# A change to a kernel

A Trainium2 kernel in Tile for eight cores. Each change is traced through the code before it is run; then its result is given, and at the end why.

## The inputs

From the reference program:

~~~python
D_MODEL = 1024
BATCH = 1
SEQ = 1024
DEPTH = 2
POOL_WINDOWS = (2, 4, 8, 16)
POOL_GROUP = D_MODEL // 8
POOL_WIDTH = POOL_GROUP * len(POOL_WINDOWS)
SSM_D_INNER = D_MODEL
SSM_HEAD_DIM = 64
SSM_HEADS = SSM_D_INNER // SSM_HEAD_DIM
SSM_GROUPS = 2
SSM_STATE = 128
SSM_CONV = 4
SSM_CHUNK = 128
SSM_CONV_DIM = SSM_D_INNER + 2 * SSM_GROUPS * SSM_STATE
EVEN_IN = POOL_WIDTH + SSM_D_INNER + SSM_CONV_DIM + SSM_HEADS
EVEN_MIX = POOL_WIDTH + SSM_D_INNER
FOX_HEADS = 8
FOX_HEAD_DIM = 64
FOX_WIDTH = FOX_HEADS * FOX_HEAD_DIM
MLA_HEADS = 8
MLA_NOPE = 64
MLA_ROPE = 32
MLA_V = 64
MLA_Q_RANK = 512
MLA_KV_RANK = 256
ROPE_THETA = 10000.0
ODD_IN = 3 * FOX_WIDTH + FOX_HEADS + MLA_Q_RANK + MLA_KV_RANK + MLA_ROPE
ODD_MIX = FOX_WIDTH + MLA_HEADS * MLA_V
ATTN_BLOCK = 128
D_FF = -(-8 * D_MODEL // (3 * 256)) * 256
DEEPNORM_ALPHA = (2 * DEPTH) ** 0.25
DEEPNORM_BETA = (8 * DEPTH) ** -0.25
N_EVEN = (DEPTH + 1) // 2
N_ODD = DEPTH // 2
LN_EPS = 1e-5
RMS_EPS = 1e-6
~~~

The reference program's inputs, by name, type and shape, before any split over the cores:

~~~text
x: bfloat16 [1, 1024, 1024]
even_w_in: bfloat16 [1, 1024, 3088]
pool_w: bfloat16 [1, 4, 128, 128]
pool_scale: bfloat16 [1, 512]
conv_w: bfloat16 [1, 4, 1536]
conv_b: bfloat16 [1, 1536]
dt_bias: bfloat16 [1, 16]
a_log: bfloat16 [1, 16]
d_skip: bfloat16 [1, 16]
ssm_norm_w: bfloat16 [1, 1024]
even_w_out: bfloat16 [1, 1536, 1024]
odd_w_in: bfloat16 [1, 1024, 2344]
fgate_b: bfloat16 [1, 8]
q_norm_w: bfloat16 [1, 512]
w_uq: bfloat16 [1, 512, 768]
kv_norm_w: bfloat16 [1, 256]
w_ukv: bfloat16 [1, 256, 1024]
odd_w_out: bfloat16 [1, 1024, 1024]
ffn_w_gate: bfloat16 [2, 1024, 2816]
ffn_w_up: bfloat16 [2, 1024, 2816]
ffn_w_down: bfloat16 [2, 2816, 1024]
ln_mix_g: bfloat16 [2, 1024]
ln_mix_b: bfloat16 [2, 1024]
ln_ffn_g: bfloat16 [2, 1024]
ln_ffn_b: bfloat16 [2, 1024]
~~~

## The kernel

This version passes the check below. Parts that the changes do not touch are left out, as marked.

~~~python
from contextlib import ExitStack
import numpy as np
import ml_dtypes
import concourse.bass as bass
from concourse import mybir
BF = mybir.dt.bfloat16
H = mybir.dt.float16
F32 = mybir.dt.float32
ACT = mybir.ActivationFunctionType
OP = mybir.AluOpType
AX = mybir.AxisListType
ALPHA = float((2 * 2) ** 0.25)
G8 = [list(range(8))]
LN_EPS = 1e-5
RMS_EPS = 1e-6
BIG = -1.0e30
INFLIGHT = 3
NLOC = 6
def input_shard_spec():
    return {}
def _consts():
    b16 = ml_dtypes.bfloat16
# ... lines 23 to 25 left out
    tri = (i[:, None] <= i[None, :]).astype(np.float32)
# ... lines 27 to 34 left out
    band = np.zeros((2, 144, 4, 128), np.float32)
# ... lines 36 to 51 left out
def kernel(tc, ins, outs):
# ... lines 53 to 55 left out
    dr = {k: nc.inline_tensor(v, name="cst_" + k) for k, v in cst.items()}
    pid = nc.sync.partition_id()
    V, S, P, PE = nc.vector, nc.scalar, nc.gpsimd, nc.tensor
# ... lines 59 to 65 left out
    ):
        xbig = cm.tile([128, 8192], H, name="xbig")
        hr = [cm.tile([128, 8, 128], H, name="hr%d" % j) for j in range(2)]
        yo = cm.tile([128, 8, 128], H, name="yo")
        rdt = cm.tile([128, 8, 4], F32, name="rdt")
        rlf = cm.tile([128, 8, 1], F32, name="rlf")
# ... lines 72 to 79 left out
        free_sems = list(cc.sems)
        def exchange(*parts, mode="rearrange"):
            done = []
            for d, s_, pat in parts:
                sem = free_sems.pop(0)
                done.append((sem, cc.remote_dma_broadcast_einops(d, s_, remote_sem=sem, **{mode: pat}), d))
            trig = cc.triggers[-1]
            for sem, n, d in done:
                cc.wait_inc(sem, n, acquire=[d])
            return trig
        sb_even = tc.sbuf_pool(name="even", bufs=1)
        sb = sb_even.__enter__()
        def bank(shape=(128, 512), dt=F32, p=ppa):
            return p.tile(list(shape), dt, name="bank", tag="bank")
        def bankb(shape=(128, 512), dt=F32):
            return bank(shape, dt, ppb)
        wdma = []
        gate = [None]
        def wdep(inst):
            if len(wdma) >= INFLIGHT:
                tc.add_manual_dep(inst.ins, wdma[-INFLIGHT].ins.name,
                                  mybir.DependencyInfo(mybir.DependencyClass.Sync, mybir.DependencyReason.DATA),
                                  reason="bounded weight stream")
            if gate[0] is not None:
                tc.add_manual_dep(inst.ins, gate[0].ins.name,
                                  mybir.DependencyInfo(mybir.DependencyClass.Sync, mybir.DependencyReason.DATA),
                                  reason="weight stream held behind an exchange")
                gate[0] = None
            wdma.append(inst)
        def load_w(src, rows, c0, c1, r0=0, eng=None):
            n = c1 - c0 if isinstance(c0, int) else 256
            cols = slice(c0, c1) if isinstance(c0, int) else bass.ds(c0, n)
            t = wp.tile([128, rows, n], BF, name="w", tag="w")
            wdep((eng or nc.sync).dma_start(out=t[:], in_=src[r0 * 128:(r0 + rows) * 128, cols].rearrange("(k p) n -> p k n", p=128)))
            return t
        S.preload_act_table_set("natural_log_exp_and_others")
        W = ins["even_w_in"][0]
        w_c = load_w(W, 8, 2816, 3088, eng=nc.scalar)
        pk_ = cp.tile([128, 4, 128], BF, name="pk_")
        nc.scalar.dma_start(out=pk_[:], in_=dr["pk"][:, :].rearrange("p (a b) -> p a b", a=4))
        ident, trib, maskA, maskB = (pk_[:, j, :] for j in range(4))
        vec = cp.tile([32, 128], BF, name="vec")
        vcw = cp.tile([16, 128], BF, name="vcw")
        V.memset(vec[:], 0.0)
        V.memset(vcw[:], 0.0)
        mhalf = cp.tile([128, 1], F32, name="mhalf")
        V.memset(mhalf[:], -0.5)
        ones_b = cp.tile([128, 1], BF, name="ones_b")
        V.memset(ones_b[:], 1.0)
        ones_f = cp.tile([128, 128], F32, name="ones_f")
        V.memset(ones_f[:], 1.0)
        identh = cp.tile([128, 128], H, name="identh")
        V.tensor_copy(out=identh[:], in_=ident)
        tri = cp.tile([128, 128], F32, name="tri")
        V.tensor_copy(out=tri[:], in_=trib)
        xo = sb.tile([128, 1024], BF, name="xo")
        xh = sb.tile([16, 1024], BF, name="xh")
        x = ins["x"]
        nc.sync.dma_start(out=xo[:], in_=x[0, bass.ds(pid * 128, 128), :])
        w_b = load_w(W, 8, 2560, 2816)
        w_x = [load_w(W, 8, 1536, 1792)]
        cw, cb = ins["conv_w"][0], ins["conv_b"]
        grp = nc.s_assert_within(pid >> 2, 0, 1)
        offs = [pid * 128, grp * 128 + 1024, grp * 128 + 1280]
        for j in range(3):
# ... lines 145 to 147 left out
        dsk = cp.tile([128, 1], BF, name="dsk")
# ... lines 149 to 152 left out
        dtb = cp.tile([128, 16], BF, name="dtb")
        P.dma_start(out=dtb[:], in_=ins["dt_bias"][0:1, :].broadcast_to([128, 16]))
        alg = cp.tile([128, 16], BF, name="alg")
        P.dma_start(out=alg[:], in_=ins["a_log"][0:1, :].broadcast_to([128, 16]))
        sel = cp.tile([32, 16, 128], BF, name="sel")
        P.dma_start(out=sel[:], in_=dr["sel"][:, :].rearrange("p (a b) -> p a b", a=16))
        R_NW, R_PS, R_QN, R_KN = 0, 8, 12, 16
        def vrow(r, n, src):
            P.dma_start(out=vec[r:r + n, :], in_=src)
# ... lines 162 to 165 left out
        fgb = cp.tile([128, 8], BF, name="fgb")
        P.dma_start(out=fgb[:], in_=ins["fgate_b"][0:1, :].broadcast_to([128, 8]))
        w_fl = cp.tile([128, 8, 8], BF, name="w_fl")
        P.dma_start(out=w_fl[:], in_=ins["odd_w_in"][0][:, 1536:1544].rearrange("(k p) n -> p k n", p=128))
        def warm(n):
            wb = bank()
            for _ in range(n):
                PE.matmul(wb[:], ident, pk_[:], start=True, stop=True)
        xT = cm.tile([128, 8, 128], BF, name="xT0", tag="xT", bufs=2)
        xhT = cm.tile([128, 8, 16], BF, name="xhT")
        pb = bank([128, 8, 128], BF)
        for k in range(8):
            PE.transpose(pb[:, k, :], xo[:, k * 128:(k + 1) * 128], ident)
        V.tensor_copy(out=xT[:, 0:4, :], in_=pb[:, 0:4, :])
        S.copy(out=xT[:, 4:8, :], in_=pb[:, 4:8, :])
        sxbc = [sb.tile([128, 8, 128], H, name="sxbc%d" % j) for j in range(3)]
        pdt = bankb([128, 16])
        for k in range(8):
            PE.matmul(pdt[:], xT[:, k, :], w_c[:, k, 256:272], start=(k == 0), stop=(k == 7))
        sdt = sb.tile([128, 8, 4], F32, name="sdt")
        zt = sb.tile([128, 16], F32, name="zt")
        V.tensor_add(zt[:], pdt[:], dtb[:])
        za = sb.tile([128, 16], F32, name="za")
        V.scalar_tensor_tensor(out=za[:], in0=zt[:], scalar=-1.0, in1=zt[:], op0=OP.mult, op1=OP.max)
        S.activation(za[:], za[:], ACT.Exp, scale=-1.0)
        S.activation(za[:], za[:], ACT.Ln, bias=1.0)
        ea = sb.tile([128, 16], F32, name="ea")
        S.activation(ea[:], alg[:], ACT.Exp)
        V.scalar_tensor_tensor(out=sdt[:, :, 0:2], in0=zt[:].rearrange("p (s e) -> p s e", e=2), scalar=0.0,
                               in1=za[:].rearrange("p (s e) -> p s e", e=2), op0=OP.max, op1=OP.add)
        V.scalar_tensor_tensor(out=sdt[:, :, 2:4], in0=sdt[:, :, 0:2], scalar=-1.0,
                               in1=ea[:].rearrange("p (s e) -> p s e", e=2), op0=OP.mult, op1=OP.mult)
# ... lines 198 to 202 left out
        for m in (2, 3, 0, 1):
            typ, g = 1 + m // 2, m % 2
            eng = V.tensor_copy if g == 0 else S.copy
            eng(out=sxbc[typ][:, 4 * g:4 * g + 4, :], in_=pbc[:, m:m + 1, :].broadcast_to([128, 4, 128]))
        exchange(*[(cin[j], sxbc[j][:], "R p S t -> S p R t") for j in (1, 2)])
        pv_ = bankb([128, 16], BF)
        PE.transpose(pv_[:], vcw[:], pk_[0:16, 0, 0:16])
        colc = cp.tile([128, 16], F32, name="colc")
        V.tensor_copy(out=colc[:], in_=pv_[:])
        diag = cp.tile([128, 12, 128], BF, name="diag")
# ... lines 213 to 215 left out
        def in_x(m):
            for k in range(8):
                PE.matmul(pxs[m // 4][:, m % 4, :], w_x[m // 2][:, k, (m % 2) * 128:(m % 2) * 128 + 128], xT[:, k, :], start=(k == 0), stop=(k == 7))
        def evac_x(j):
            V.tensor_copy(out=sxbc[0][:, 4 * j:4 * j + 2, :], in_=pxs[j][:, 0:2, :])
            S.copy(out=sxbc[0][:, 4 * j + 2:4 * j + 4, :], in_=pxs[j][:, 2:4, :])
# ... lines 222 to 228 left out
        ah2 = sb.tile([128, 2, 16], BF, name="ah2")
        V.tensor_copy(out=ah2[:, 0, :], in_=pac[:])
# ... lines 231 to 233 left out
        ahl = sb.tile([32, 128], BF, name="ahl")
        V.tensor_copy(out=ahl[:], in_=pat[:])
        nahl = sb.tile([32, 128], BF, name="nahl")
        V.tensor_scalar(nahl[:], pat[:], -1.0, None, OP.mult)
        in_x(6)
        in_x(7)
        evac_x(1)
        gate[0] = exchange((cin[0], sxbc[0][:], "R p S t -> S p R t"))
        dtc = sb.tile([128, 16], F32, name="dtc")
        V.tensor_copy(out=dtc[:].rearrange("p (c h) -> p c h", h=2), in_=rdt[:, :, 0:2])
        dskf = cp.tile([128, 1], F32, name="dskf")
        V.tensor_copy(out=dskf[:], in_=dsk[:])
        E = sb.tile([128, 8, 2, 128], BF, name="E")
        ELf = sb.tile([128, 8, 2], F32, name="ELf")
        L = sb.tile([128, 8, 2, 128], BF, name="L")
# ... lines 249 to 260 left out
        dd = sb.tile([128, 16], F32, name="dd")
        V.tensor_tensor(dd[:].unsqueeze(2), dtc[:].unsqueeze(2), L[:].rearrange("p c h t -> p (c h) t")[:, :, 127:128], OP.mult)
        w_z += [load_w(W, 8, 512 + 256 * j, 768 + 256 * j) for j in range(1, 4)]
        nc.sync.dma_start(out=xh[:], in_=x[0, bass.ds(((pid + 7) % 8) * 128 + 112, 16), :])
        w_u = [load_w(W, 4, 0, 512, 4 * j) for j in range(2)]
        band = cp.tile([128, 4, 128], BF, name="band")
        bandh = cp.tile([16, 4, 128], BF, name="bandh")
        fst = nc.s_assert_within((pid + 7) >> 3, 0, 1)
        nc.sync.dma_start(out=band[:], in_=dr["band"][bass.ds(fst, 1), 0:128, :].rearrange("o p (g t) -> (o p) g t", g=4))
        nc.sync.dma_start(out=bandh[:], in_=dr["band"][bass.ds(fst, 1), 128:144, :].rearrange("o p (g t) -> (o p) g t", g=4))
        poolw = cp.tile([128, 4, 128], BF, name="poolw")
        nc.sync.dma_start(out=poolw[:], in_=ins["pool_w"][0].rearrange("g c d -> c g d"))
        wo = [load_w(ins["even_w_out"][0], 2, 0, 1024, 2 * j) for j in range(6)]
        rope = cp.tile([128, 32], F32, name="rope")
        nc.sync.dma_start(out=rope[:], in_=dr["rope"][bass.ds(pid * 128, 128), :])
        cv = [sb.tile([128, 1024], H, name="cv%d" % j) for j in range(3)]
# ... lines 277 to 288 left out
        Bt = sb.tile([128, 8, 128], BF, name="Bt", tag="sxbc1")
        xdt = sb.tile([128, 8, 2, 64], BF, name="xdt")
        xdd = sb.tile([128, 8, 2, 64], BF, name="xdd", tag="sxbc2")
        xsT = sb.tile([128, 8, 128], BF, name="xsT")
        cbm = sb.tile([128, 8, 128], BF, name="cbm")
        M = sb.tile([128, 8, 2, 128], BF, name="M")
        Ce = sb.tile([128, 8, 2, 128], BF, name="Ce")
# ... lines 296 to 298 left out
        V.tensor_copy(out=Bt[:], in_=pt[:])
# ... lines 300 to 304 left out
        S.copy(out=xsT[:], in_=pt2[:])
# ... lines 306 to 310 left out
        for q in range(2):
# ... lines 312 to 315 left out
            S.copy(out=cbm[:, 4 * q:4 * q + 4, :], in_=pcb[:])
        def z_group(j):
            pz = bankb([128, 4, 128])
            for m in range(4):
                for k in range(8):
                    PE.matmul(pz[:, m, :], w_z[2 * j + m // 2][:, k, (m % 2) * 128:(m % 2) * 128 + 128], xT[:, k, :], start=(k == 0), stop=(k == 7))
            return pz
        def silu_z(j, pz):
            S.activation(sz[:, 4 * j:4 * j + 4, :], pz[:], ACT.Silu)
        def mmul(q):
            s_ = slice(4 * q, 4 * q + 4)
            V.tensor_tensor(M[:, s_, :, :], L[:, s_, :, :], cbm[:, s_, :].unsqueeze(2).broadcast_to([128, 4, 2, 128]), OP.mult)
        sz = sb.tile([128, 8, 128], H, name="sz")
        szw = sb.tile([128, 8, 128], H, name="szw")
        hst = [sb.tile([128, 2, 64], F32, name="hst%d" % c, tag="hst", bufs=2) for c in range(8)]
        hb = [sb.tile([128, 2, 64], BF, name="hb%d" % c) for c in range(8)]
        psts = []
        def states(q):
            pst = bank([128, 4, 2, 64])
            for i in range(4 - q):
                c = 4 * q + i
                PE.matmul(pst[:, i, :, :], Bt[:, c, :], xdd[:, c, :, :], start=True, stop=True)
            psts.append(pst)
        def step(c):
            if c == 0:
                V.tensor_copy(out=hst[1][:], in_=psts[0][:, 0, :, :])
            else:
                for h in range(2):
                    V.scalar_tensor_tensor(out=hst[c + 1][:, h, :], in0=hst[c][:, h, :], scalar=ELf[:, c, h:h + 1],
                                           in1=psts[c // 4][:, c % 4, h, :], op0=OP.mult, op1=OP.add)
            S.copy(out=hb[c + 1][:], in_=hst[c + 1][:])
        ysrc = sb.tile([128, 8, 128], H, name="ysrc", tag="sxbc0")
        def y_out(q):
            py = bank([128, 4, 128])
            for i in range(4):
                c = 4 * q + i
                for h in range(2):
                    o = py[64 * h:64 * h + 64, i, :]
                    if c > 0:
                        PE.matmul(o, hb[c][:, h, :], Ce[:, c, h, :], start=True, stop=False)
                    PE.matmul(o, xdt[:, c, h, :], M[:, c, h, :], start=(c == 0), stop=True)
            V.scalar_tensor_tensor(out=ysrc[:, 4 * q:4 * q + 4, :].rearrange("p a t -> p (a t)"),
                                   in0=xs[:, 512 * q:512 * q + 512], scalar=dskf[:, 0:1],
                                   in1=py[:].rearrange("p a t -> p (a t)"), op0=OP.mult, op1=OP.add)
        pz0 = z_group(0)
        states(0)
# ... lines 362 to 364 left out
        for c in (1, 2, 3):
            step(c)
        silu_z(0, pz0)
        mmul(1)
        for c in (4, 5, 6):
            step(c)
        pz1 = z_group(1)
        silu_z(1, pz1)
        pu = bankb()
        for k in range(8):
            PE.matmul(pu[:], xT[:, k, :], w_u[k // 4][:, k % 4, :], start=(k == 0), stop=(k == 7))
        ut = sb.tile([128, 512], H, name="ut")
        S.copy(out=ut[:], in_=pu[:])
        y_out(0)
        y_out(1)
        yr = yo
        exchange((yr[:], ysrc[:], "R p S t -> S p R t"))
        pvb = bankb([128, 32], BF)
        PE.transpose(pvb[:], vec[:], pk_[0:32, 0, 0:32])
        col = cp.tile([128, 32], F32, name="col")
        V.tensor_copy(out=col[:], in_=pvb[:])
        P.tensor_tensor(szw[:], sz[:], col[:, R_NW:R_NW + 8].unsqueeze(2).broadcast_to([128, 8, 128]), OP.mult)
        pb2 = bankb([128, 8, 16], BF)
        for k in range(8):
            PE.transpose(pb2[:, k, :], xh[:, k * 128:(k + 1) * 128], pk_[0:16, 0, 0:16])
        V.tensor_copy(out=xhT[:], in_=pb2[:])
        puh = bankb([16, 512])
        for k in range(8):
            PE.matmul(puh[:], xhT[:, k, :], w_u[k // 4][:, k % 4, :], start=(k == 0), stop=(k == 7))
        uh = sb.tile([16, 512], H, name="uh")
        S.copy(out=uh[:], in_=puh[:])
        pd = bankb([128, 4, 128])
        for g in range(4):
            PE.matmul(pd[:, g, :], ut[:, g * 128:(g + 1) * 128], band[:, g, :], start=True, stop=False)
            PE.matmul(pd[:, g, :], uh[:, g * 128:(g + 1) * 128], bandh[:, g, :], start=False, stop=True)
        dT = sb.tile([128, 4, 128], H, name="dT")
        S.copy(out=dT[:], in_=pd[:])
        pyp = bankb([128, 4, 128])
        for g in range(4):
            PE.matmul(pyp[:, g, :], poolw[:, g, :], dT[:, g, :], start=True, stop=True)
        ypT = sb.tile([128, 4, 128], H, name="ypT")
        V.tensor_tensor(ypT[:], pyp[:], col[:, R_PS:R_PS + 4].unsqueeze(2).broadcast_to([128, 4, 128]), OP.mult)
        base = cm.tile([128, 1024], F32, name="base", tag="xr", bufs=2)
        for hf in range(2):
            pm = bankb()
            for g in range(4):
                PE.matmul(pm[:], ypT[:, g, :], wo[g // 2][:, g % 2, hf * 512:hf * 512 + 512], start=(g == 0), stop=(g == 3))
            V.scalar_tensor_tensor(out=base[:, hf * 512:hf * 512 + 512], in0=xo[:, hf * 512:hf * 512 + 512],
                                   scalar=ALPHA, in1=pm[:], op0=OP.mult, op1=OP.add)
        def rstd_of(dst, src, eps, scale=1.0):
            V.tensor_scalar(dst, src, scale, eps, OP.mult, OP.add)
            P.tensor_tensor(dst, dst, mhalf[:], OP.pow)
        def load_gb(g_row, b_row):
            rows = []
            for nm_, src_row in (("gb", g_row), ("bb", b_row)):
                t = cm.tile([128, 1024], H, name=nm_, tag="bcr", bufs=2)
                P.dma_start(out=t[:], in_=src_row.broadcast_to([128, 1024]))
                rows.append(t)
            return rows
        def ln_stats(st):
            mv = cm.tile([128, 2], F32, name="mv", bufs=2)
            V.bn_aggr(out=mv[:], in_=st[:].rearrange("p a b -> p (a b)"))
            rs = cm.tile([128, 1], F32, name="rs", bufs=2)
            rstd_of(rs[:], mv[:, 1:2], LN_EPS)
            return mv, rs
        def layer_norm(r, st, gb, bb):
            pbs = [bank([128, 4, 128], F32) for _ in range(2)]
            for c in range(8):
                PE.matmul(pbs[c // 4][:, c % 4, :], bb[:, c * 128:c * 128 + 128], identh[:], start=(c % 4 == 0), stop=False)
            warm(8)
            mv, rs = ln_stats(st)
            rg = cm.tile([128, 1024], H, name="rg")
            for hf in range(2):
                s_ = slice(hf * 512, hf * 512 + 512)
                V.tensor_tensor(rg[:, s_], r[:, s_], gb[:, s_], OP.mult)
            dg = cm.tile([128, 2, 128], H, name="dg")
            V.tensor_scalar(dg[:, 0, :], identh[:], rs[:, 0:1], None, OP.mult)
            nb = cm.tile([128, 1], F32, name="nb", bufs=2)
            V.scalar_tensor_tensor(out=nb[:], in0=mv[:, 0:1], scalar=-1.0, in1=rs[:], op0=OP.mult, op1=OP.mult)
            V.tensor_scalar(dg[:, 1, :], identh[:], nb[:, 0:1], None, OP.mult)
            xT = cm.tile([128, 8, 128], H, name="xT", tag="xT", bufs=2)
            for c in range(8):
                PE.matmul(pbs[c // 4][:, c % 4, :], rg[:, c * 128:c * 128 + 128], dg[:, 0, :], start=False, stop=False)
                PE.matmul(pbs[c // 4][:, c % 4, :], gb[:, c * 128:c * 128 + 128], dg[:, 1, :], start=False, stop=(c % 4 == 3))
            V.tensor_copy(out=xT[:, 0:4, :], in_=pbs[0][:])
            S.copy(out=xT[:, 4:8, :], in_=pbs[1][:])
            def residual():
                n = cm.tile([128, 1024], H, name="n")
                S.activation(n[:], r[:], ACT.Identity, scale=rs[:, 0:1], bias=nb[:, 0:1])
                xr = cm.tile([128, 1024], F32, name="xr", tag="xr", bufs=2)
                P.tensor_tensor(xr[:], n[:], gb[:], OP.mult)
                P.tensor_tensor(xr[:], xr[:], bb[:], OP.add)
                return xr
            return xT, residual
        def final_norm(r, st, gb, bb):
            mv, rs = ln_stats(st)
            nb = cm.tile([128, 1], F32, name="nb", bufs=2)
            V.scalar_tensor_tensor(out=nb[:], in0=mv[:, 0:1], scalar=-1.0, in1=rs[:], op0=OP.mult, op1=OP.mult)
            y = cm.tile([128, 1024], BF, name="y", tag="xr", bufs=2)
            n = cm.tile([128, 1024], H, name="n")
            S.activation(n[:, 512:], r[:, 512:], ACT.Identity, scale=rs[:, 0:1], bias=nb[:, 0:1])
            V.tensor_scalar(n[:, 0:512], r[:, 0:512], rs[:, 0:1], nb[:, 0:1], OP.mult, OP.add)
            for hf in range(2):
                s_ = slice(512 * hf, 512 * hf + 512)
                V.tensor_tensor(n[:, s_], n[:, s_], gb[:, s_], OP.mult)
                V.tensor_tensor(y[:, s_], n[:, s_], bb[:, s_], OP.add)
            return y
        def ffn(l, xT, residual):
            wgt, wup, wdn = ins["ffn_w_gate"][l], ins["ffn_w_up"][l], ins["ffn_w_down"][l]
            fp = tc.sbuf_pool(name="ffn%d" % l, bufs=1, reuse_waits="tile")
            fb = fp.__enter__()
            hs = [fb.tile([128, 8, 128], H, name="hs%d" % j) for j in range(2)]
            wl = [(load_w(wgt, 8, 256 * j, 256 * j + 256), load_w(wup, 8, 256 * j, 256 * j + 256)) for j in range(NLOC // 2)]
            off = pid * 256 + NLOC * 128
            wtp = (load_w(wgt, 8, off, None), load_w(wup, 8, off, None))
            wds = {f: load_w(wdn, 2, 0, 1024, f) for f in range(0, 8, 2)}
            gate[0] = exchange(*[(xa[j], xT[:, 4 * j:4 * j + 4, :], "R p k t -> S p R k t") for j in range(2)], mode="repeat")
            wds.update({f: load_w(wdn, 2, 0, 1024, f) for f in range(8, 22, 2)})
            xr = residual()
            nxt = load_gb(ins["ln_ffn_g"][l:l + 1, :], ins["ln_ffn_b"][l:l + 1, :])
            hT = cm.tile([128, NLOC, 128], H, name="hT")
            for j in range(NLOC // 2):
                wg, wu = wl[j]
                pg = bankb([128, 4, 128])
                for m in range(4):
                    w = wg if m < 2 else wu
                    for k in range(8):
                        PE.matmul(pg[:, m, :], w[:, k, (m % 2) * 128:(m % 2) * 128 + 128], xT[:, k, :], start=(k == 0), stop=(k == 7))
                sg = cm.tile([128, 512], H, name="sgt", bufs=2)
                sgv = sg[:, 0:256].rearrange("p (a t) -> p a t", a=2)
                S.activation(sgv, pg[:, 0:2, :], ACT.Silu)
                V.tensor_tensor(hT[:, 2 * j:2 * j + 2, :], sgv, pg[:, 2:4, :], OP.mult)
            pd = [bank(), bank()]
            def down(n_, f, lt, hf):
                PE.matmul(pd[hf][:], lt, wds[f - f % 2][:, f % 2, hf * 512:hf * 512 + 512], start=(n_ == 0), stop=(n_ == 21))
            for f in range(NLOC):
                for hf in range(2):
                    down(f, f, hT[:, f, :], hf)
            for m in range(2):
                for hf in range(2):
                    pg = [bank([128, 4, 128]), bankb([128, 4, 128])]
                    for k in range(8):
                        for i in range(2):
                            PE.matmul(pg[i][:], wtp[i][:, k, m * 128:m * 128 + 128], xa[k // 4][:, 4 * hf:4 * hf + 4, k % 4, :],
                                      start=(k == 0), stop=(k == 7))
                    sg = cm.tile([128, 512], H, name="sgt", bufs=2)
                    sgv = sg[:].rearrange("p (a t) -> p a t", a=4)
                    S.activation(sgv, pg[0][:], ACT.Silu)
                    V.tensor_tensor(hs[m][:, 4 * hf:4 * hf + 4, :], sgv, pg[1][:], OP.mult)
                exchange((hr[m][:], hs[m][:], "R p S t -> S p R t"))
            for R_ in range(8):
                for hf in range(2):
                    down(NLOC + R_, NLOC + 2 * R_, hr[0][:, R_, :], hf)
            for hf in range(2):
                for R_ in range(8):
                    down(NLOC + 8 + R_, NLOC + 2 * R_ + 1, hr[1][:, R_, :], hf)
            out_ = resid(pd, xr)
            fp.__exit__(None, None, None)
            return out_ + (nxt,)
        def resid(pd, xr, scale=None):
            r = cm.tile([128, 1024], H, name="r")
            st = cm.tile([128, 2, 6], F32, name="st", bufs=2)
            for hf in range(2):
                s_ = slice(hf * 512, hf * 512 + 512)
                if scale is None:
                    V.scalar_tensor_tensor(out=r[:, s_], in0=xr[:, s_], scalar=ALPHA, in1=pd[hf][:], op0=OP.mult, op1=OP.add)
                else:
                    V.scalar_tensor_tensor(out=r[:, s_], in0=pd[hf][:], scalar=scale, in1=xr[:, s_], op0=OP.mult, op1=OP.add)
                V.bn_stats(out=st[:, hf, :], in_=r[:, s_])
            return r, st
        gb0 = load_gb(ins["ln_mix_g"][0:1, :], ins["ln_mix_b"][0:1, :])
        y2 = sb.tile([128, 8, 128], H, name="y2")
        y1 = sb.tile([128, 8, 128], BF, name="y1")
        V.tensor_tensor(y2[:], yr[:], szw[:], OP.mult)
        V.tensor_tensor(y1[:], yr[:], sz[:], OP.mult)
        S.activation(y1[:], y1[:], ACT.Square)
        pd = [bank(), bank()]
        pss = bank([128, 1])
        for hf in range(2):
# ... lines 544 to 548 left out
        rsn = sb.tile([128, 1], F32, name="rsn")
        rstd_of(rsn[:], pss[:], RMS_EPS, 1.0 / 1024)
        r, st = resid(pd, base, rsn[:, 0:1])
        xT1, xr1 = layer_norm(r, st, *gb0)
        sb_even.__exit__(None, None, None)
        r, st, gb1 = ffn(0, xT1, xr1)
        xT2, res2 = layer_norm(r, st, *gb1)
        sb_odd = tc.sbuf_pool(name="odd", bufs=1, reuse_waits="tile")
        sb = sb_odd.__enter__()
        WO = ins["odd_w_in"][0]
# ... lines 559 to 565 left out
        sfx = sb.tile([128, 8, 196], BF, name="sfx")
        sml = sb.tile([128, 8, 258], H, name="sml")
# ... lines 568 to 570 left out
        DT = (BF, H)
        qTs = [sb.tile([128, 1024], DT[h], name="qT%d" % h) for h in range(2)]
        kTs = [sb.tile([128, 1024], DT[h], name="kT%d" % h) for h in range(2)]
# ... lines 574 to 586 left out
        slf = sb.tile([128, 8, 1], F32, name="slf")
        fz = sb.tile([128, 8], F32, name="fz")
        V.tensor_add(fz[:], pkv[:, 288:296], fgb[:])
        fa = sb.tile([128, 8], F32, name="fa")
        V.scalar_tensor_tensor(out=fa[:], in0=fz[:], scalar=-1.0, in1=fz[:], op0=OP.mult, op1=OP.max)
        S.activation(fa[:], fa[:], ACT.Exp, scale=-1.0)
        S.activation(fa[:], fa[:], ACT.Ln, bias=1.0)
        V.scalar_tensor_tensor(out=slf[:, :, 0], in0=fz[:], scalar=0.0, in1=fa[:], op0=OP.min, op1=OP.subtract)
        exchange((rlf[:], slf[:], "R p S e -> S p R e"))
        krf = sb.tile([128, 32], F32, name="krf")
        V.tensor_copy(out=krf[:], in_=pkv[:, 256:288])
        junk = sb.tile([128, 512], BF, name="junk")
        ssq = sb.tile([128, 2], F32, name="ssq")
        S.activation(junk[:, 0:256], pkv[:, 0:256], ACT.Square, scale=float(256 ** -0.5), accum_out=ssq[:, 1:2])
        S.activation(junk[:], pcq[:], ACT.Square, scale=float(512 ** -0.5), accum_out=ssq[:, 0:1])
        rsq = sb.tile([128, 2], F32, name="rsq")
        V.tensor_scalar(rsq[:], ssq[:], RMS_EPS, None, OP.add)
        P.tensor_tensor(rsq[:], rsq[:], mhalf[:].broadcast_to([128, 2]), OP.pow)
        kt_ = sb.tile([128, 64], F32, name="kt_")
        kro = sb.tile([128, 1, 32], BF, name="kro")
# ... lines 607 to 612 left out
        P.tensor_copy(out=sml[:, :, 160:192], in_=kro[:].broadcast_to([128, 8, 32]))
        cqn = sb.tile([128, 768], H, name="cqn")
        V.tensor_scalar(cqn[:, 0:512], pcq[:], rsq[:, 0:1], float(96 ** -0.5), OP.mult, OP.mult)
        V.tensor_scalar(cqn[:, 512:768], pkv[:, 0:256], rsq[:, 1:2], None, OP.mult)
        cqT = sb.tile([128, 6, 128], H, name="cqT")
        for j, w in enumerate((w_q, w_k, w_v)):
# ... lines 619 to 623 left out
            elif j == 1:
# ... lines 625 to 628 left out
                V.tensor_tensor(cqT[:], ptc[:], col[:, R_QN:R_QN + 6].unsqueeze(2).broadcast_to([128, 6, 128]), OP.mult)
            else:
                S.copy(out=sfx[:, :, 130:194], in_=pq[:])
        exchange((rfx, sfx[:], "R p S e -> S p R e"))
        qrf = sb.tile([128, 8, 32], F32, name="qrf")
# ... lines 634 to 647 left out
        rt = sb.tile([128, 8, 64], F32, name="rt")
# ... lines 649 to 652 left out
        V.tensor_tensor(sml[:, :, 64:80], rt[:, :, 0:16], rt[:, :, 16:32], OP.subtract)
        P.tensor_tensor(sml[:, :, 80:96], rt[:, :, 32:48], rt[:, :, 48:64], OP.add)
        gate[0] = exchange((rml, sml[:], "R p S e -> S p R e"))
        xr2 = res2()
        gb2 = load_gb(ins["ln_mix_g"][1:2, :], ins["ln_mix_b"][1:2, :])
        wout = []
        OW = ins["odd_w_out"][0]
        for j in range(4):
            t = wp.tile([128, 2, 1024], BF, name="w", tag="w")
            for hh in range(2):
                wdep(nc.sync.dma_start(out=t[64 * hh:64 * hh + 64, :, :],
                                       in_=OW[512 * hh + 128 * j:512 * hh + 128 * j + 128, :].rearrange("(r p) n -> p r n", p=64)))
            wout.append(t)
        lfx = sb.tile([128, 8], F32, name="lfx")
        V.memset(lfx[:, 0:1], 0.0)
        for c in range(1, 8):
            V.tensor_add(lfx[:, c:c + 1], lfx[:, c - 1:c], rlf[:, c - 1, :])
        pf = bank([128, 8])
        PE.matmul(pf[:], tri[:], rlf[:].rearrange("p r e -> p (r e)"), start=True, stop=False)
        PE.matmul(pf[:], ones_f[:], lfx[:], start=False, stop=True)
        fhl = sb.tile([128, 8, 2], BF, name="fhl")
        V.tensor_scalar(fhl[:, :, 0], pf[:], -1.0, None, OP.mult)
        V.scalar_tensor_tensor(out=fhl[:, :, 1], in0=pf[:], scalar=-1.0, in1=fhl[:, :, 0], op0=OP.mult, op1=OP.subtract)
        osrc = sb.tile([128, 8, 128], H, name="osrc")
        SRC, IDN, KR, V0 = (rfx, rml), (ident, identh[:]), (66, 96), (130, 192)
        mx = [sb.tile([128, 8, 2], F32, name="mx%d" % h) for h in range(2)]
        nm = [sb.tile([128, 8], F32, name="nm%d" % h) for h in range(2)]
        nhl = [sb.tile([128, 8, 2], DT[h], name="nhl%d" % h) for h in range(2)]
        PTs = [[sb.tile([128, 4 + 4 * c, 512], BF, name="PT%d%d" % (h, c)) for c in range(2)] for h in range(2)]
        def load_heads(h):
            dk, src = (64, 96)[h], SRC[h]
            if h == 0:
                V.tensor_copy(out=rfx[:, :, 128:130], in_=fhl[:])
            pk, pq = bank([128, 8, 128], DT[h]), bank([128, 8, 128], DT[h])
            for c in range(8):
                PE.transpose(pk[0:KR[h], c, :], src[:, c, dk:dk + KR[h]], IDN[h])
            for c in range(8):
                PE.transpose(pq[0:dk, c, :], src[:, c, 0:dk], IDN[h])
            S.copy(out=kTs[h][0:KR[h], :], in_=pk[0:KR[h], :, :].rearrange("p c t -> p (c t)"))
            V.tensor_copy(out=qTs[h][0:dk, :], in_=pq[0:dk, :, :].rearrange("p c t -> p (c t)"))
        def pass1(h, i, c):
            n = min(512, (i + 1) * 128 - c * 512)
            p1 = bankb()
            dg = (c == i // 4)
            PE.matmul(p1[:, 0:n], qTs[h][0:KR[h], i * 128:i * 128 + 128], kTs[h][0:KR[h], c * 512:c * 512 + n], start=True, stop=not dg)
            if dg:
                PE.matmul(p1[:, n - 128:n], ident, maskA, start=False, stop=True)
            V.reduce_max(out=mx[h][:, i, c:c + 1], in_=p1[:, 0:n], axis=AX.X)
        def neg_max(h, c):
            s_ = slice(4 * c, 4 * c + 4)
            if c:
                V.tensor_tensor(mx[h][:, s_, 0], mx[h][:, s_, 0], mx[h][:, s_, 1], OP.max)
            V.tensor_scalar(nhl[h][:, s_, 0], mx[h][:, s_, 0], -1.0, None, OP.mult)
            V.scalar_tensor_tensor(out=nhl[h][:, s_, 1], in0=mx[h][:, s_, 0], scalar=-1.0, in1=nhl[h][:, s_, 0], op0=OP.mult, op1=OP.subtract)
        def aug(h, c):
            pm = bank([128, 4, 128], DT[h])
            for ii in range(4):
                PE.transpose(pm[96:98, ii, :], nhl[h][:, 4 * c + ii, :], IDN[h], tile_position=(0, 96))
            S.copy(out=qTs[h][96:98, 512 * c:512 * c + 512], in_=pm[96:98, :, :].rearrange("p c t -> p (c t)"))
        def pass2(h, c, j):
            qs = max(j * 128, c * 512)
            n = (c + 1) * 512 - qs
            dg = (j * 128 >= c * 512)
            p2 = bank()
            PE.matmul(p2[:, 0:n], kTs[h][0:98, j * 128:j * 128 + 128], qTs[h][0:98, qs:qs + n], start=True, stop=not dg)
            if dg:
                PE.matmul(p2[:, 0:128], ident, maskB, start=False, stop=True)
            S.activation(PTs[h][c][:, j, qs - 512 * c:512], p2[:, 0:n], ACT.Exp)
        def pv(h, c):
            po = bank([128, 4, 128])
            for ii in range(4):
                i = 4 * c + ii
                for j in range(i + 1):
                    PE.matmul(po[:, ii, 0:65], PTs[h][c][:, j, ii * 128:ii * 128 + 128], SRC[h][:, j, V0[h]:V0[h] + 65], start=(j == 0), stop=(j == i))
            return po
        def norm(h, c, po):
            rc = sb.tile([128, 4, 1], F32, name="rc", bufs=2)
            V.reciprocal(rc[:], po[:, :, 64:65])
            V.tensor_tensor(osrc[:, 4 * c:4 * c + 4, 64 * h:64 * h + 64], po[:, :, 0:64], rc[:].broadcast_to([128, 4, 64]), OP.mult)
        late = [(i, c) for i in range(4, 8) for c in range(2)]
# ... lines 733 to 736 left out
        for j in range(3):
            pass1(0, *late[j])
        aug(0, 0)
        for j in range(4):
            pass2(0, 0, j)
            pass1(0, *late[3 + j])
        pass1(0, *late[7])
        neg_max(0, 1)
        po = pv(0, 0)
        load_heads(1)
        norm(0, 0, po)
        for i in range(3):
            pass1(1, i, 0)
        aug(0, 1)
        pass1(1, 3, 0)
        neg_max(1, 0)
        for j in range(8):
            pass2(0, 1, j)
            if j == 5:
                aug(1, 0)
            if 1 < j < 5:
                pass1(1, *late[j - 2])
        po = pv(0, 1)
        for j in range(4):
            pass2(1, 0, j)
            pass1(1, *late[3 + j])
        norm(0, 1, po)
        pass1(1, *late[7])
        neg_max(1, 1)
        po = pv(1, 0)
        aug(1, 1)
        norm(1, 0, po)
        for j in range(8):
            pass2(1, 1, j)
        norm(1, 1, pv(1, 1))
        orc = yo
        exchange((orc[:], osrc[:], "R p S e -> S p R e"))
        po = bank([128, 8, 128], H)
        oT = sb.tile([128, 8, 128], H, name="oT")
        for c in range(8):
            PE.transpose(po[:, c, :], orc[:, c, :], identh[:])
        V.tensor_copy(out=oT[:, 0:4, :], in_=po[:, 0:4, :])
        S.copy(out=oT[:, 4:8, :], in_=po[:, 4:8, :])
        pd = [bank(), bank()]
        for hf in range(2):
            for c in range(8):
                PE.matmul(pd[hf][:], oT[:, c, :], wout[c // 2][:, c % 2, hf * 512:hf * 512 + 512], start=(c == 0), stop=(c == 7))
        r, st = resid(pd, xr2)
        xT3, xr3 = layer_norm(r, st, *gb2)
        sb_odd.__exit__(None, None, None)
        r, st, (gb, bb) = ffn(1, xT3, xr3)
        y = final_norm(r, st, gb, bb)
        exchange(*[(yall[hf], y[:, 256 * hf:256 * hf + 256], "R p c -> S p R c") for hf in range(4)], mode="repeat")
        for hf in range(4):
# ... lines 791 to 793 left out
~~~

## The check

Each version is built for the chip and then run in the instruction-level simulator with its race detector on. The run must end, and the outputs must be finite and agree with the reference within bounds. A version can fail by a data race, a semaphore race, a deadlock, NaN or inf, wrong values, a read of memory that it has not written, or a refusal by the build. The simulator fills memory that was never written with NaN and refuses most reads of bytes that still belong to an earlier tile. Tile gives a tile its slot at its first write; tiles of one tag take their slots in the order in which the code first writes them, while other ready work may be reordered; a deadlock over slots is found when the kernel is built.

## Change 1, to the kernel above

~~~diff
--- before.py
+++ after.py
@@ -136,6 +136,12 @@
         xh = sb.tile([16, 1024], BF, name="xh")
         x = ins["x"]
         nc.sync.dma_start(out=xo[:], in_=x[0, bass.ds(pid * 128, 128), :])
+        nc.sync.dma_start(out=xh[:], in_=x[0, bass.ds(((pid + 7) % 8) * 128 + 112, 16), :])
+        band = cp.tile([128, 4, 128], BF, name="band")
+        bandh = cp.tile([16, 4, 128], BF, name="bandh")
+        fst = nc.s_assert_within((pid + 7) >> 3, 0, 1)
+        nc.sync.dma_start(out=band[:], in_=dr["band"][bass.ds(fst, 1), 0:128, :].rearrange("o p (g t) -> (o p) g t", g=4))
+        nc.sync.dma_start(out=bandh[:], in_=dr["band"][bass.ds(fst, 1), 128:144, :].rearrange("o p (g t) -> (o p) g t", g=4))
         w_b = load_w(W, 8, 2560, 2816)
         w_x = [load_w(W, 8, 1536, 1792)]
         cw, cb = ins["conv_w"][0], ins["conv_b"]
@@ -172,12 +178,19 @@
             for _ in range(n):
                 PE.matmul(wb[:], ident, pk_[:], start=True, stop=True)
         xT = cm.tile([128, 8, 128], BF, name="xT0", tag="xT", bufs=2)
-        xhT = cm.tile([128, 8, 16], BF, name="xhT")
         pb = bank([128, 8, 128], BF)
         for k in range(8):
             PE.transpose(pb[:, k, :], xo[:, k * 128:(k + 1) * 128], ident)
         V.tensor_copy(out=xT[:, 0:4, :], in_=pb[:, 0:4, :])
         S.copy(out=xT[:, 4:8, :], in_=pb[:, 4:8, :])
+        xp = sb.tile([128, 8, 4, 128], H, name="xp")
+        def pool_x(k, eng):
+            pq = bankb([128, 4, 128])
+            PE.matmul(pq[:], xo[:, k * 128:k * 128 + 128], band[:], start=True, stop=False)
+            PE.matmul(pq[:], xh[:, k * 128:k * 128 + 128], bandh[:], start=False, stop=True)
+            eng(out=xp[:, k, :, :], in_=pq[:])
+        pool_x(0, V.tensor_copy)
+        pool_x(1, V.tensor_copy)
         sxbc = [sb.tile([128, 8, 128], H, name="sxbc%d" % j) for j in range(3)]
         pdt = bankb([128, 16])
         for k in range(8):
@@ -205,6 +218,8 @@
             eng = V.tensor_copy if g == 0 else S.copy
             eng(out=sxbc[typ][:, 4 * g:4 * g + 4, :], in_=pbc[:, m:m + 1, :].broadcast_to([128, 4, 128]))
         exchange(*[(cin[j], sxbc[j][:], "R p S t -> S p R t") for j in (1, 2)])
+        pool_x(2, S.copy)
+        pool_x(3, S.copy)
         pv_ = bankb([128, 16], BF)
         PE.transpose(pv_[:], vcw[:], pk_[0:16, 0, 0:16])
         colc = cp.tile([128, 16], F32, name="colc")
@@ -235,6 +250,7 @@
         V.tensor_copy(out=ahl[:], in_=pat[:])
         nahl = sb.tile([32, 128], BF, name="nahl")
         V.tensor_scalar(nahl[:], pat[:], -1.0, None, OP.mult)
+        pool_x(4, S.copy)
         in_x(6)
         in_x(7)
         evac_x(1)
@@ -261,13 +277,7 @@
         dd = sb.tile([128, 16], F32, name="dd")
         V.tensor_tensor(dd[:].unsqueeze(2), dtc[:].unsqueeze(2), L[:].rearrange("p c h t -> p (c h) t")[:, :, 127:128], OP.mult)
         w_z += [load_w(W, 8, 512 + 256 * j, 768 + 256 * j) for j in range(1, 4)]
-        nc.sync.dma_start(out=xh[:], in_=x[0, bass.ds(((pid + 7) % 8) * 128 + 112, 16), :])
         w_u = [load_w(W, 4, 0, 512, 4 * j) for j in range(2)]
-        band = cp.tile([128, 4, 128], BF, name="band")
-        bandh = cp.tile([16, 4, 128], BF, name="bandh")
-        fst = nc.s_assert_within((pid + 7) >> 3, 0, 1)
-        nc.sync.dma_start(out=band[:], in_=dr["band"][bass.ds(fst, 1), 0:128, :].rearrange("o p (g t) -> (o p) g t", g=4))
-        nc.sync.dma_start(out=bandh[:], in_=dr["band"][bass.ds(fst, 1), 128:144, :].rearrange("o p (g t) -> (o p) g t", g=4))
         poolw = cp.tile([128, 4, 128], BF, name="poolw")
         nc.sync.dma_start(out=poolw[:], in_=ins["pool_w"][0].rearrange("g c d -> c g d"))
         wo = [load_w(ins["even_w_out"][0], 2, 0, 1024, 2 * j) for j in range(6)]
@@ -357,60 +367,52 @@
             V.scalar_tensor_tensor(out=ysrc[:, 4 * q:4 * q + 4, :].rearrange("p a t -> p (a t)"),
                                    in0=xs[:, 512 * q:512 * q + 512], scalar=dskf[:, 0:1],
                                    in1=py[:].rearrange("p a t -> p (a t)"), op0=OP.mult, op1=OP.add)
-        pz0 = z_group(0)
+        for k in (5, 6, 7):
+            pool_x(k, S.copy)
         states(0)
         states(1)
         step(0)
         mmul(0)
         for c in (1, 2, 3):
             step(c)
-        silu_z(0, pz0)
+        pz0 = z_group(0)
         mmul(1)
-        for c in (4, 5, 6):
-            step(c)
-        pz1 = z_group(1)
-        silu_z(1, pz1)
-        pu = bankb()
-        for k in range(8):
-            PE.matmul(pu[:], xT[:, k, :], w_u[k // 4][:, k % 4, :], start=(k == 0), stop=(k == 7))
-        ut = sb.tile([128, 512], H, name="ut")
-        S.copy(out=ut[:], in_=pu[:])
-        y_out(0)
-        y_out(1)
-        yr = yo
-        exchange((yr[:], ysrc[:], "R p S t -> S p R t"))
         pvb = bankb([128, 32], BF)
         PE.transpose(pvb[:], vec[:], pk_[0:32, 0, 0:32])
         col = cp.tile([128, 32], F32, name="col")
-        V.tensor_copy(out=col[:], in_=pvb[:])
-        P.tensor_tensor(szw[:], sz[:], col[:, R_NW:R_NW + 8].unsqueeze(2).broadcast_to([128, 8, 128]), OP.mult)
-        pb2 = bankb([128, 8, 16], BF)
-        for k in range(8):
-            PE.transpose(pb2[:, k, :], xh[:, k * 128:(k + 1) * 128], pk_[0:16, 0, 0:16])
-        V.tensor_copy(out=xhT[:], in_=pb2[:])
-        puh = bankb([16, 512])
-        for k in range(8):
-            PE.matmul(puh[:], xhT[:, k, :], w_u[k // 4][:, k % 4, :], start=(k == 0), stop=(k == 7))
-        uh = sb.tile([16, 512], H, name="uh")
-        S.copy(out=uh[:], in_=puh[:])
+        for c in (4, 5):
+            step(c)
+        silu_z(0, pz0)
+        step(6)
+        y_out(0)
         pd = bankb([128, 4, 128])
         for g in range(4):
-            PE.matmul(pd[:, g, :], ut[:, g * 128:(g + 1) * 128], band[:, g, :], start=True, stop=False)
-            PE.matmul(pd[:, g, :], uh[:, g * 128:(g + 1) * 128], bandh[:, g, :], start=False, stop=True)
+            for k in range(8):
+                PE.matmul(pd[:, g, :], w_u[k // 4][:, k % 4, g * 128:g * 128 + 128], xp[:, k, g, :], start=(k == 0), stop=(k == 7))
+        y_out(1)
+        early0 = [(load_w(ins["ffn_w_gate"][0], 8, 256 * j, 256 * j + 256), load_w(ins["ffn_w_up"][0], 8, 256 * j, 256 * j + 256)) for j in range(2)]
+        yr = yo
+        gate[0] = exchange((yr[:], ysrc[:], "R p S t -> S p R t"))
+        V.tensor_copy(out=col[:], in_=pvb[:])
         dT = sb.tile([128, 4, 128], H, name="dT")
         S.copy(out=dT[:], in_=pd[:])
+        pz1 = z_group(1)
         pyp = bankb([128, 4, 128])
         for g in range(4):
             PE.matmul(pyp[:, g, :], poolw[:, g, :], dT[:, g, :], start=True, stop=True)
         ypT = sb.tile([128, 4, 128], H, name="ypT")
         V.tensor_tensor(ypT[:], pyp[:], col[:, R_PS:R_PS + 4].unsqueeze(2).broadcast_to([128, 4, 128]), OP.mult)
+        silu_z(1, pz1)
+        for j in range(2):
+            s_ = slice(4 * j, 4 * j + 4)
+            P.tensor_tensor(szw[:, s_], sz[:, s_], col[:, R_NW + 4 * j:R_NW + 4 * j + 4].unsqueeze(2).broadcast_to([128, 4, 128]), OP.mult)
         base = cm.tile([128, 1024], F32, name="base", tag="xr", bufs=2)
+        pms = []
         for hf in range(2):
             pm = bankb()
             for g in range(4):
                 PE.matmul(pm[:], ypT[:, g, :], wo[g // 2][:, g % 2, hf * 512:hf * 512 + 512], start=(g == 0), stop=(g == 3))
-            V.scalar_tensor_tensor(out=base[:, hf * 512:hf * 512 + 512], in0=xo[:, hf * 512:hf * 512 + 512],
-                                   scalar=ALPHA, in1=pm[:], op0=OP.mult, op1=OP.add)
+            pms.append(pm)
         def rstd_of(dst, src, eps, scale=1.0):
             V.tensor_scalar(dst, src, scale, eps, OP.mult, OP.add)
             P.tensor_tensor(dst, dst, mhalf[:], OP.pow)
@@ -448,9 +450,9 @@
                 PE.matmul(pbs[c // 4][:, c % 4, :], gb[:, c * 128:c * 128 + 128], dg[:, 1, :], start=False, stop=(c % 4 == 3))
             V.tensor_copy(out=xT[:, 0:4, :], in_=pbs[0][:])
             S.copy(out=xT[:, 4:8, :], in_=pbs[1][:])
+            n = cm.tile([128, 1024], H, name="n")
+            S.activation(n[:], r[:], ACT.Identity, scale=rs[:, 0:1], bias=nb[:, 0:1])
             def residual():
-                n = cm.tile([128, 1024], H, name="n")
-                S.activation(n[:], r[:], ACT.Identity, scale=rs[:, 0:1], bias=nb[:, 0:1])
                 xr = cm.tile([128, 1024], F32, name="xr", tag="xr", bufs=2)
                 P.tensor_tensor(xr[:], n[:], gb[:], OP.mult)
                 P.tensor_tensor(xr[:], xr[:], bb[:], OP.add)
@@ -469,12 +471,13 @@
                 V.tensor_tensor(n[:, s_], n[:, s_], gb[:, s_], OP.mult)
                 V.tensor_tensor(y[:, s_], n[:, s_], bb[:, s_], OP.add)
             return y
-        def ffn(l, xT, residual):
+        def ffn(l, xT, residual, early=()):
             wgt, wup, wdn = ins["ffn_w_gate"][l], ins["ffn_w_up"][l], ins["ffn_w_down"][l]
             fp = tc.sbuf_pool(name="ffn%d" % l, bufs=1, reuse_waits="tile")
             fb = fp.__enter__()
             hs = [fb.tile([128, 8, 128], H, name="hs%d" % j) for j in range(2)]
-            wl = [(load_w(wgt, 8, 256 * j, 256 * j + 256), load_w(wup, 8, 256 * j, 256 * j + 256)) for j in range(NLOC // 2)]
+            wl = list(early)
+            wl += [(load_w(wgt, 8, 256 * j, 256 * j + 256), load_w(wup, 8, 256 * j, 256 * j + 256)) for j in range(len(wl), NLOC // 2)]
             off = pid * 256 + NLOC * 128
             wtp = (load_w(wgt, 8, off, None), load_w(wup, 8, off, None))
             wds = {f: load_w(wdn, 2, 0, 1024, f) for f in range(0, 8, 2)}
@@ -538,6 +541,9 @@
         V.tensor_tensor(y2[:], yr[:], szw[:], OP.mult)
         V.tensor_tensor(y1[:], yr[:], sz[:], OP.mult)
         S.activation(y1[:], y1[:], ACT.Square)
+        for hf in range(2):
+            V.scalar_tensor_tensor(out=base[:, hf * 512:hf * 512 + 512], in0=xo[:, hf * 512:hf * 512 + 512],
+                                   scalar=ALPHA, in1=pms[hf][:], op0=OP.mult, op1=OP.add)
         pd = [bank(), bank()]
         pss = bank([128, 1])
         for hf in range(2):
@@ -551,7 +557,7 @@
         r, st = resid(pd, base, rsn[:, 0:1])
         xT1, xr1 = layer_norm(r, st, *gb0)
         sb_even.__exit__(None, None, None)
-        r, st, gb1 = ffn(0, xT1, xr1)
+        r, st, gb1 = ffn(0, xT1, xr1, early0)
         xT2, res2 = layer_norm(r, st, *gb1)
         sb_odd = tc.sbuf_pool(name="odd", bufs=1, reuse_waits="tile")
         sb = sb_odd.__enter__()
@@ -629,6 +635,16 @@
                 V.tensor_tensor(cqT[:], ptc[:], col[:, R_QN:R_QN + 6].unsqueeze(2).broadcast_to([128, 6, 128]), OP.mult)
             else:
                 S.copy(out=sfx[:, :, 130:194], in_=pq[:])
+        lfx = sb.tile([128, 8], F32, name="lfx")
+        V.memset(lfx[:, 0:1], 0.0)
+        for c in range(1, 8):
+            V.tensor_add(lfx[:, c:c + 1], lfx[:, c - 1:c], rlf[:, c - 1, :])
+        pf = bank([128, 8])
+        PE.matmul(pf[:], tri[:], rlf[:].rearrange("p r e -> p (r e)"), start=True, stop=False)
+        PE.matmul(pf[:], ones_f[:], lfx[:], start=False, stop=True)
+        fhl = sb.tile([128, 8, 2], BF, name="fhl")
+        V.tensor_scalar(fhl[:, :, 0], pf[:], -1.0, None, OP.mult)
+        V.scalar_tensor_tensor(out=fhl[:, :, 1], in0=pf[:], scalar=-1.0, in1=fhl[:, :, 0], op0=OP.mult, op1=OP.subtract)
         exchange((rfx, sfx[:], "R p S e -> S p R e"))
         qrf = sb.tile([128, 8, 32], F32, name="qrf")
         for j in range(2):
@@ -653,8 +669,6 @@
         V.tensor_tensor(sml[:, :, 64:80], rt[:, :, 0:16], rt[:, :, 16:32], OP.subtract)
         P.tensor_tensor(sml[:, :, 80:96], rt[:, :, 32:48], rt[:, :, 48:64], OP.add)
         gate[0] = exchange((rml, sml[:], "R p S e -> S p R e"))
-        xr2 = res2()
-        gb2 = load_gb(ins["ln_mix_g"][1:2, :], ins["ln_mix_b"][1:2, :])
         wout = []
         OW = ins["odd_w_out"][0]
         for j in range(4):
@@ -663,16 +677,6 @@
                 wdep(nc.sync.dma_start(out=t[64 * hh:64 * hh + 64, :, :],
                                        in_=OW[512 * hh + 128 * j:512 * hh + 128 * j + 128, :].rearrange("(r p) n -> p r n", p=64)))
             wout.append(t)
-        lfx = sb.tile([128, 8], F32, name="lfx")
-        V.memset(lfx[:, 0:1], 0.0)
-        for c in range(1, 8):
-            V.tensor_add(lfx[:, c:c + 1], lfx[:, c - 1:c], rlf[:, c - 1, :])
-        pf = bank([128, 8])
-        PE.matmul(pf[:], tri[:], rlf[:].rearrange("p r e -> p (r e)"), start=True, stop=False)
-        PE.matmul(pf[:], ones_f[:], lfx[:], start=False, stop=True)
-        fhl = sb.tile([128, 8, 2], BF, name="fhl")
-        V.tensor_scalar(fhl[:, :, 0], pf[:], -1.0, None, OP.mult)
-        V.scalar_tensor_tensor(out=fhl[:, :, 1], in0=pf[:], scalar=-1.0, in1=fhl[:, :, 0], op0=OP.mult, op1=OP.subtract)
         osrc = sb.tile([128, 8, 128], H, name="osrc")
         SRC, IDN, KR, V0 = (rfx, rml), (ident, identh[:]), (66, 96), (130, 192)
         mx = [sb.tile([128, 8, 2], F32, name="mx%d" % h) for h in range(2)]
@@ -688,8 +692,9 @@
                 PE.transpose(pk[0:KR[h], c, :], src[:, c, dk:dk + KR[h]], IDN[h])
             for c in range(8):
                 PE.transpose(pq[0:dk, c, :], src[:, c, 0:dk], IDN[h])
-            S.copy(out=kTs[h][0:KR[h], :], in_=pk[0:KR[h], :, :].rearrange("p c t -> p (c t)"))
-            V.tensor_copy(out=qTs[h][0:dk, :], in_=pq[0:dk, :, :].rearrange("p c t -> p (c t)"))
+            for c in range(0, 8, 4):
+                S.copy(out=kTs[h][0:KR[h], c * 128:c * 128 + 512], in_=pk[0:KR[h], c:c + 4, :].rearrange("p c t -> p (c t)"))
+                (V.tensor_copy if h == 0 else S.copy)(out=qTs[h][0:dk, c * 128:c * 128 + 512], in_=pq[0:dk, c:c + 4, :].rearrange("p c t -> p (c t)"))
         def pass1(h, i, c):
             n = min(512, (i + 1) * 128 - c * 512)
             p1 = bankb()
@@ -738,39 +743,39 @@
             pass1(0, *late[j])
         aug(0, 0)
         for j in range(4):
+            pass1(0, *late[3 + j])
             pass2(0, 0, j)
-            pass1(0, *late[3 + j])
         pass1(0, *late[7])
         neg_max(0, 1)
-        po = pv(0, 0)
         load_heads(1)
-        norm(0, 0, po)
+        norm(0, 0, pv(0, 0))
         for i in range(3):
             pass1(1, i, 0)
         aug(0, 1)
         pass1(1, 3, 0)
         neg_max(1, 0)
-        for j in range(8):
+        for j in range(3):
             pass2(0, 1, j)
-            if j == 5:
-                aug(1, 0)
-            if 1 < j < 5:
-                pass1(1, *late[j - 2])
-        po = pv(0, 1)
+            pass1(1, *late[j])
+        aug(1, 0)
+        for j in range(3, 8):
+            pass2(0, 1, j)
+            pass1(1, *late[j])
+        neg_max(1, 1)
         for j in range(4):
             pass2(1, 0, j)
-            pass1(1, *late[3 + j])
-        norm(0, 1, po)
-        pass1(1, *late[7])
-        neg_max(1, 1)
-        po = pv(1, 0)
+        po1 = pv(0, 1)
         aug(1, 1)
-        norm(1, 0, po)
+        po2 = pv(1, 0)
         for j in range(8):
             pass2(1, 1, j)
+        norm(0, 1, po1)
+        norm(1, 0, po2)
         norm(1, 1, pv(1, 1))
         orc = yo
         exchange((orc[:], osrc[:], "R p S e -> S p R e"))
+        xr2 = res2()
+        gb2 = load_gb(ins["ln_mix_g"][1:2, :], ins["ln_mix_b"][1:2, :])
         po = bank([128, 8, 128], H)
         oT = sb.tile([128, 8, 128], H, name="oT")
         for c in range(8):
~~~

### Trace

1. Hunks in order.
   - `xh`, `band`, `bandh` loads move up on the sync queue.
   - `xhT` goes. `xp` (8x4x128 fp16, 8192 B) and `pool_x` arrive, using ppb tag "bank".
   - `pool_x(2..4)` are inserted; the old loads are deleted.
   - Even-layer tail: `pool_x(5..7)`, `pd` from `w_u` and `xp`, `early0` (4 tiles, tag "w"), `gate[0]` on the `yr` exchange, split `szw`, `pms` held.
   - `n` is written inside `layer_norm`; `ffn` takes `early`; `base` is computed later.
   - `lfx`/`pf`/`fhl` move before the `sfx` exchange; `res2()` and `gb2` move after the `orc` exchange.
   - `load_heads` copies are halved and the attention order is changed.

2. Is the new pooling the same arithmetic? Before: `ut = x·Wu`, then `pd[:,g] = ut_gᵀ·band_g + uh_gᵀ·bandh_g`. Now `pool_x(k)` gives `xo_kᵀ·band + xh_kᵀ·bandh`, a [128, 512] result, and `pd[:,g]` sums `w_u[k//4][:, k%4, g*128:..]ᵀ · xp[:,k,g,:]` over k.
   - k=0 uses w_u[0] row 0, k=3 w_u[0] row 3, k=7 w_u[1] row 3. `load_w(W, 4, 0, 512, 4*j)` puts input rows 512j onward there, so they match.
   - Matrix products associate, so the value is equal up to fp16 rounding of `xp` in place of `ut`.
   - Operands: bf16 with bf16 in `pool_x`, K=128 then K=16 (`xh` and `bandh` both have 16 partitions); bf16 with fp16 in `pd`, a pairing the old `ut`/`band` matmul had. Output is 512 fp32, one bank.

3. Do the four `pd` groups in one bank break each other? Each g runs k=0..7 with `start=(k==0)` and finishes before g+1 starts. The Trainium skill's PSUM page says a start matmul clears written-bits over the bank, not data. At g=1 the data of g=0 stays and no later matmul adds to it. In `pool_x` one group of two matmuls fills the bank: the first overwrites, the second adds.

4. Are new reads written first?
   - `pool_x(0)` reads `xo`, `xh`, `band`, `bandh`, all of whose DMAs are now above it; Tile inserts the waits.
   - `xp[:,k]` is written for k=0,1 (V), 2,3,4 and 5,6,7 (S): all eight before `pd`.
   - `col` is allocated early but written by `V.tensor_copy(out=col[:], in_=pvb[:])`, ahead of `ypT` and `szw`.
   - `szw` halves use sz[0:4] and sz[4:8], after both `silu_z` calls, with weight columns 0..3 and 4..7. The GpSimd operands are all SBUF.
   - Printed uses of `ut`, `uh`, `xhT` are all gone; a use in left-out lines cannot be checked.

5. Can ppb banks jam? Its size is in left-out lines.
   - In the tail, after `pool_x(5..7)`, the order is pz0, pvb, pd, pz1, pyp, pm0, pm1. With two slots: pd needs pz0's release by `silu_z(0)`, which precedes it; pz1 needs pvb or pd released, by the `col` copy and the `dT` copy, both before it; pyp and pm follow likewise.
   - pm0 and pm1 are held until `base`, after `y1` waits on `yr`. No `bankb` call runs between `pms` and `base`. `base` depends on the exchange, which depends on `ysrc` only.
   - Around `pool_x(4)`, the pool and release of `pxs` are partly left out; one more short-lived bank is needed there.

6. Does `early0` create a slot cycle in "w"? Tile order by index: w_c 0, w_b 1, w_x 2–5, w_z 6–9, w_u 10–11, wo 12–17, early 18–21. The sequence of loads is unchanged, since `wl` begins with `early` and goes on at j=2.
   - Suppose early tile 18 must wait for w_z[2] or w_z[3], read by `z_group(1)` later in the code. That group needs `xT`, `w_z` and a ppb bank. The bank comes from releases in step 5, none of which needs the early loads.
   - Waiting for wo[2..5] (14–17) needs tile 21 to reuse one of 14–17, a pool of 7 or fewer. The old order loads six `wo` and two `w_u` before `z_group` finishes, and also holds w_z; the count is not printed, yet a pool so small is implausible.

7. Does the gate now point at something wrong? `gate[0] = exchange(yr…)` is consumed by the first `load_w` in `ffn(0)`, the gate pair j=2. Its trigger depends on `ysrc`, local work not fed by that load. The later `gate[0]` in `ffn` is set after `wds` 0..6, so the earlier one is already cleared.

8. `n`, `r`, `xr`, `bcr` lifetimes.
   - `n` of norm 1 is read by `residual()` in `ffn(0)`, before norm 2 writes `n`. Norm 2's `n` is read by `res2()` after `orc`, before norm 3. One slot suffices.
   - `r` is read by `n` before the next `resid`.
   - "xr" order stays base, xr1, xr2. base is read by `resid` before xr2's first write.
   - "bcr": gb1/bb1 are read by `res2()`, then `gb2` reuses both slots; code order agrees. `xr2` is written before `resid(pd, xr2)`.

9. `fhl` early: `rlf` is waited for by `wait_inc` in its own exchange, printed above. `pf` takes one ppa bank, freed by two V ops. Every core sends `slf` before waiting, so no cross-core cycle arises. `fhl` still precedes the `rfx` patch in `load_heads(0)`.

10. Attention order. `late` has 8 pairs.
    - Head 0 takes 0–2, 3–6, 7, then `neg_max(0,1)`. Head 1 takes 0–2, then 3–7, then `neg_max(1,1)`: complete.
    - `aug(1,0)` follows `neg_max(1,0)` and precedes `pass2(1,0,·)`; `aug(1,1)` precedes `pass2(1,1,·)`. `pv(0,1)` follows all eight `pass2(0,1)`.
    - ppa: po1 and po2 are held while `pass2(1,1)` rotates, so three banks are needed. `ffn` holds two `pd` banks while `bank([128,4,128])` rotates, so ppa has at least three.
    - `load_heads` halves cover columns 0:512 and 512:1024, from chunks 0:4 and 4:8, of single banks; Tile orders same-bank engines.

11. Remote buffers: `yo` is rewritten only at `orc`, after ffn exchanges that follow the local `y1`/`y2` reads. `rfx`/`rml` (any shared base is set in left-out lines) are last read before `osrc` is sent. Semaphore count is unchanged: the same exchanges in the same order.

12. Space: `xp` adds 8192 B; `ut`, `uh` (1024 each) and `xhT` (256) leave, net about 5.9 KB per partition. The total needs the left-out pool sizes, so it cannot be formed.

13. Weighing: no certain fault was found. The riskiest new access is `pd` reading `xp[:, k, g, :]` for all k, closed by `for k in (5, 6, 7): pool_x(k, S.copy)` ahead of it. What remains open is space and the unseen slot counts. The forecast is a pass.

Verdict before the run: it passes the check (chance of passing: 77 in 100).

### Result

The version passed the check.

## Why change 1 passed

A near version deadlocked:

~~~text
concourse.bass_interp.DeadlockException: Deadlock detected!
Tile gb_1455 (needed by I-1456, InstDMACopy from kernel.py::423) is waiting for a slot of tag 'bcr' of pool 'cm' (bufs=2); all of that tag's slots are held by bb_960, gb_958.
If the tiles on a line above must be live at the same time, raise bufs= for their tag or give some of them another tag.
Core 0, ins I-1458, InstDMACopy from kernel.py::423 deadlocked waiting for instruction I-1456, InstDMACopy from kernel.py::423 to start in instruction I-1458
Core 0, ins I-1825, InstRemoteDMABroadcastHostgenTriggerAnt from kernel.py::85 deadlocked waiting for instruction I-1458, InstDMACopy from kernel.py::423 to start in instruction I-1825
[cut]
~~~

From that version to this one:

~~~diff
--- before.py
+++ after.py
@@ -670,5 +670,4 @@
         P.tensor_tensor(sml[:, :, 80:96], rt[:, :, 32:48], rt[:, :, 48:64], OP.add)
         gate[0] = exchange((rml, sml[:], "R p S e -> S p R e"))
-        gb2 = load_gb(ins["ln_mix_g"][1:2, :], ins["ln_mix_b"][1:2, :])
         wout = []
         OW = ins["odd_w_out"][0]
@@ -777,4 +776,5 @@
         exchange((orc[:], osrc[:], "R p S e -> S p R e"))
         xr2 = res2()
+        gb2 = load_gb(ins["ln_mix_g"][1:2, :], ins["ln_mix_b"][1:2, :])
         po = bank([128, 8, 128], H)
         oT = sb.tile([128, 8, 128], H, name="oT")
~~~

The most fragile place is tag `bcr`: `load_gb` takes both of its slots (`bufs=2`), and `gb2` must reuse the pair held by `gb1`/`bb1`. Those are last read in `residual()`: `P.tensor_tensor(xr[:], n[:], gb[:], OP.mult)`, then the add of `bb`. Change 1 moves `xr2 = res2()` behind the `orc` exchange. The kernel stays sound because `gb2 = load_gb(...)` moves with it and stands directly after that line, so both readers precede the new tiles' first write.

The near version moved only `res2()` and left `gb2` before `wout`. Its message names that: `gb_1455` waits for a `bcr` slot, both held by `bb_960, gb_958` (likely the pair loaded in `ffn(0)`). I-1458 waits for I-1456, and the remote-DMA trigger I-1825 waits for I-1458. The rest is cut; likely the trigger, and `res2()`'s Pool reads placed after it, queue behind these Pool DMAs, so the reads that would free the slots cannot start.

The deciding rule is from the message: a tile's first write cannot run while all slots of its tag are held. In the kernel before the change, `xr2 = res2()` stood right before `gb2`. The cycle was found at build, so the near version never reached the simulated run.

The trace in hindsight. Step 8 decided it: "gb1/bb1 are read by `res2()`, then `gb2` reuses both slots; code order agrees." That is the order the near version broke.

In step 5, `base` itself reads only `xo` and `pms`; its link to the exchange is that it stands after `y1` on VectorE in the code. Step 13 named `pd` reading `xp` as the riskiest access; the near run points to `bcr` instead. The recounts hold: 8192 − 1024 − 1024 − 256 = 5888 B; three ppa banks; tile 21 reaching one of 14–17 needs 7 slots or fewer.

Steps 5, 6, 11 and 12 leaned on left-out lines: the ppb size, the "w" slot count ("implausible" was a guess), where `rfx`/`rml` live, and the space total. The pass settles that space and slots suffice in the simulator and build; the chip was not run.

To carry over. When a deferred reader such as `res2()` is moved later past other work, check every tag whose tiles it still reads: where the reader queues behind the first write of the next tiles of that tag, a `bufs=2` tag whose slots are all still held can deadlock at build, so first write those tiles after it in code, raise `bufs=` or give them another tag.
